# A change to a kernel

A Trainium2 kernel in raw Bass. Each change is traced through the code before it is run; then its result is given, and at the end why.

## The inputs

From the reference program:

~~~python
D_MODEL = 1024
BATCH = 1
SEQ = 512
DEPTH = 2
HEAD_DIM = 64
ROPE_DIM = HEAD_DIM // 4
ROPE_THETA = 500000.0
Q_BLOCK = 128
LN_EPS = 1e-5
DIFF_HEADS = 4
NSA_HEADS = 8
NSA_KV_HEADS = 2
NSA_CMP_LEN = 32
NSA_CMP_STRIDE = 16
NSA_CMP_HIDDEN = 256
NSA_SEL_LEN = 64
NSA_TOPK = 8
NSA_WINDOW = 512
NSA_Q_BLOCK = 64
NSA_N_BRANCH = 3
NSA_BIG = 1e4
NEG = -1e30
FOX_HEADS = D_MODEL // HEAD_DIM
FOX_WIDTH = FOX_HEADS * HEAD_DIM
D_FF = 4 * D_MODEL
ALPHA = (2 * DEPTH) ** 0.25
BETA = (8 * DEPTH) ** -0.25
N_EVEN = (DEPTH + 1) // 2
N_ODD = DEPTH // 2
DIFF_QK = DIFF_HEADS * 2 * HEAD_DIM
DIFF_V = DIFF_HEADS * 2 * HEAD_DIM
NSA_Q = NSA_HEADS * HEAD_DIM
NSA_KV = NSA_KV_HEADS * HEAD_DIM
EVEN_SPLITS = (DIFF_QK, DIFF_QK, DIFF_V, NSA_Q, NSA_KV, NSA_KV, NSA_KV, NSA_KV, NSA_KV, NSA_KV, NSA_HEADS * NSA_N_BRANCH)
EVEN_COLS = sum(EVEN_SPLITS)
EVEN_MIX = DIFF_V + NSA_Q
ODD_SPLITS = (FOX_WIDTH, FOX_WIDTH, FOX_WIDTH, FOX_HEADS)
ODD_COLS = sum(ODD_SPLITS)
DEPTH_2 = 1
def setup_inputs(seed=0):
    out = dict(first_inputs(seed))
    for name, value in second_inputs(seed + 1).items():
        if name != "x":
            out[name + "_2"] = value
    return out
def setup_inputs(seed=0):
    import zlib
    import numpy as np
    out = dict(_drawn_inputs(seed))
    spreads = {}
    factors = {'diff_subln': 23.651,
     'nsa_pe': 30.325,
     'nsa_cmp_b1': 56.516,
     'ctx_2': 8.0,
     'c_ctx_2': 8.0,
     'b_ada_2': 4.245,
     'ssd_conv_b_2': 8.0,
     'ssd_dt_bias_2': 3.251,
     'ssd_d_2': 35.161,
     'ssd_norm_w_2': 4.602,
     'pool_scale_2': 8.0,
     'ln1_b_2': 2.776,
     'ffn_conv_b_2': 8.0,
     'ln2_b_2': 2.852,
     'nsa_cmp_w1': 2.95}
    for name, (base, spread) in spreads.items():
        noise = np.random.default_rng([zlib.crc32(name.encode()), seed]).standard_normal(out[name].shape)
        drawn = base * np.exp(spread * noise) if base else spread * noise
        out[name] = __import__('jax').numpy.asarray(drawn.astype(out[name].dtype))
    for name, factor in factors.items():
        out[name] = (out[name] * factor).astype(out[name].dtype)
    return out
~~~

## The kernel

This version passes the check below. Parts that the changes do not touch are left out, as marked.

~~~python
import math
from contextlib import ExitStack
import numpy as np
import concourse.bass as bass
from concourse import mybir
F32 = mybir.dt.float32
F32R = mybir.dt.float32r
ALU = mybir.AluOpType
ACT = mybir.ActivationFunctionType
AX = mybir.AxisListType
P = 128
D = 1024
S = 512
TT = S // P
KT = D // P
HD = 64
# ... lines 17 to 21 left out
N_CMP = 31
# ... lines 23 to 33 left out
def shape_constants():
# ... lines 35 to 47 left out
    cmp_end = np.arange(N_CMP) * 16 + 31
# ... lines 49 to 64 left out
    parts = [("cos", cos), ("sin", sin), ("ident", np.eye(P)), ("swap", swap), ("causal", causal),
# ... lines 66 to 68 left out
    at, where = 0, {}
# ... lines 70 to 92 left out
class Stages:
    def __init__(self):
        self.total, self.base, self.before, self.own = {}, {}, {}, {}
    def add(self, stage, **counts):
        self.before[stage] = dict(self.total)
# ... lines 98 to 105 left out
def build(nc, A, out, debug=None):
# ... lines 107 to 151 left out
    SPLIT0, TILE0, at, tiles_at = {}, {}, 0, 0
    for stage, n, n_tiles in (("proj0", 24, 6), ("out0", 8, 6), ("mlp0", 64, 3), ("proj1", 28, 6), ("out1", 8, 6), ("mlp1", 64, 3), ("w_in", 20, 3), ("out2", 8, 6),
                              ("ffn2", 88, 2)):
        SPLIT0[stage], TILE0[stage] = at, tiles_at
        at, tiles_at = at + n, tiles_at + n_tiles
    FORGET = 1
    CONSTS = 2 * 16
    SMALL_INPUTS = 4 * 16
    GROUPS0 = ([("T", (0, 512), (("V", t, 0, 512), 1.0)) for t in range(TT)]
               + [("F", (m * P, m * P + P), (None, 1.0)) for m in range(4)]
               + [("F", (m * P, m * P + P), (None, -0.125)) for m in range(4)] * 2
               + [("F", (m * P, m * P + P), (("K", 4 + m) if m < 2 else None, 1.0)) for m in range(4)]
# ... lines 164 to 170 stand in the diff
        def sb(name, shape):
            return ctx.enter_context(nc.sbuf_tensor(name + "_sb", shape, F32))
        def pb(name):
            return ctx.enter_context(nc.psum_tensor(name, [P, 512], F32))
        def sem(name):
            return ctx.enter_context(nc.semaphore(name))
        X = sb("X", [P, TT, D])
        with ExitStack() as overlay:
            Hh, Hl, Wh, Wl, XTh, XTl, _, KSr, tabr = (overlay.enter_context(nc.sbuf_tensor(name, shape, F32R)) for name, shape in (
                ("hidden_high", [P, 16, S]), ("hidden_low", [P, 16, S]), ("weights_high", [P, 4, 1024]),
                ("weights_low", [P, 4, 1024]), ("xt_high", [P, KT, S]), ("xt_low", [P, KT, S]), ("under_raw", [P, KT, S]),
                ("staged_even", [P, 4, S]), ("table_rounded", [P, A["table"].shape[1]])))
        wide = sb("wide", [P, 32, S])
        SC = sb("SC", [P, 2, TT, S])
        PT = sb("PT", [P, TT, S])
        qb = sb("qb", [P, 2, S])
        kb = sb("kb", [P, 2, S])
        XT = sb("XT", [P, KT, S])
        ring = sb("ring", [P, 2, 4096])
        KS4 = sb("KS4", [P, 4, S])
        table = sb("table", [P, A["table"].shape[1]])
        raw = ring[:, 1, :].rearrange("p (s q n) -> p s q n", s=2, q=2)
        QT, KTT = wide[:, 0:8, :], wide[:, 8:16, :]
        x_raw = wide[:, 0:8, :]
        V = wide[:, 16:24, :].rearrange("p (t h) n -> p t (h n)", t=TT)
        O = wide[:, 24:32, :].rearrange("p (t h) n -> p t (h n)", t=TT)
        cols = sb("cols", [P, A["cols"].shape[1]])
        rows = sb("rows", [P, 2, D])
        stat = sb("stat", [P, TT, 2, 6])
        agg = sb("agg", [P, TT, 2])
        rstd = sb("rstd", [P, 4, TT])
        mnp, smp, rsp = (sb(name, [P, 2, TT, 2]) for name in ("mnp", "smp", "rsp"))
        og = sb("og", [P, TT, P])
        lamrow = og[:, 0:2, :].rearrange("p a (b n) -> p a b n", b=2)
        lam = sb("lam", [P, 8])
        gate = sb("gate", [P, TT, 24])
        w2 = sb("w2", [P, 2, 2, P])
        scratch = wide[:, 26:28, :].rearrange("p a b -> p (a b)")
        hc = scratch[:, 0:248].rearrange("p (a b) -> p a b", a=4)
        hc2 = scratch[:, 256:512].rearrange("p (a g n) -> p a g n", a=4, g=2)
        kcc = sb("kcc", [P, 2, 62])
# ... lines 212 to 217 stand in the diff
        bd = sb("bd", [P, 2, 256])
        poolw = sb("poolw", [P, 2, P])
        tks = sb("tks", [P, 160])
        ncs = sb("ncs", [P, TT, 16])
        ecs = sb("ecs", [P, TT, 16])
        nega = sb("nega", [16, 4])
        drow = sb("drow", [P, 8])
        ys = sb("ys", [P, 3, TT, 2])
        pcm = sb("pcm", [P, 2, 32])
# ... lines 227 to 233 stand in the diff
        G = [pb(f"G{i}") for i in range(4)]
        TR = [pb(f"TR{i}") for i in range(2)]
        OB = [pb(f"OB{i}") for i in range(2)]
        def tab(name, n=P):
            a, b = where[name]
            return table[0:n, a:b]
        act_buf = [tab("cos"), tab("sin")]
        ogf = og[:, :, :].rearrange("p a b -> p (a b)")
        ident = tab("ident")
        BANKS = [G, [TR[0], TR[1], OB[1], OB[0]]]
        FED = [TR, OB, G[0:2], G[2:4]]
# ... lines 245 to 253 left out
        act_out = sem("psum_emptied_by_scalar")
# ... lines 255 to 275 left out
        s_smalla = sem("scalar_small_steps")
# ... lines 277 to 344 left out
        def columns(stage, n):
            return slice(0, 8) if n >= {"proj1": 25, "w_in": 17}.get(stage, 1 << 30) else slice(0, 1024)
        def high_split(act, stage, n, i=0, first=False):
# ... lines 348 to 355 left out
            nc.scalar.activation(Wh[:, n % 4, c], raw_quarter(Q)[:, c], ACT.Copy).then_inc(w_hi, 1)
# ... lines 357 to 361 left out
        def turn_bank(t, h, stage=None):
            return G[2 * t + h] if stage == "x5" and t < 2 else (TR, OB)[t % 2][h]
# ... lines 364 to 373 left out
        C2 = dict(bada=16, dt_bias=80, a_log=81, fwd=82, bwd=83, conv=84, conv_b=108, norm=116, pool=120, ffn=122)
        def col(name, n=0, rows_=P):
            return cols2[0:rows_, C2[name] + n:C2[name] + n + 1]
        def tiles(a, b):
            return wide[:, a:b, :].rearrange("p a b -> p (a b)")
        xbcT, Z, Btok = wide[:, 0:8, :], wide[:, 11:15, :], wide[:, 15, :]
        CX = tiles(8, 11).rearrange("p (a b) -> p a b", b=CTX)
        STATE = wide[:, 8:10, :]
        CT = KS4[:, :, :].rearrange("p a (b n) -> p (a b) n", n=CTX)
        CTh, CTl = (Hl[:, a:a + 4, :].rearrange("p a (b n) -> p (a b) n", n=CTX) for a in (0, 4))
        fnetT, CXT = wide[:, 16:18, :], wide[:, 18:20, :]
        ctok = KS4[:, :, :].rearrange("p (t a) n -> p t (a n)", t=2)
        XW = wide[:, 20:24, :]
        Hn = O
        Hn1 = wide[:, 0:8, :].rearrange("p (t h) n -> p t (h n)", t=TT)
        XS, Y, FAB = wide[:, 24:28, :], wide[:, 28:32, :], wide[:, 28:32, :]
        XF, XB = wide[:, 0:4, :], wide[:, 16:20, :]
        MB = [PT, wide[:, 20:24, :]]
        def modulated(stage, t, h):
            return KS4[:, 2 * (t % 2) + h, :] if stage == "x4" else wide[:, 2 * t + h, :]
# ... lines 394 to 402 left out
        CR = rows[0:16, :, :].rearrange("p a b -> p (a b)")
# ... lines 404 to 406 left out
        def main_bank(n):
            return G[2 + n] if n < 2 else (TR + OB)[(n - 2) % 4]
# ... lines 409 to 411 left out
        SUMS = [wide[:, 15 + 16 * (m // 2), :] if m % 2 == 0 else KS4[:, m // 2, :] for m in range(4)]
        HALF = [x[:, :, :].rearrange("p a (b n) -> p (a b) n", b=2) for x in (Hh, Hl)]
        def up_bank(k):
            return (TR + OB)[k - 4] if 4 <= k < 8 else G[k % 4]
# ... lines 416 to 441 left out
        def fox_tensor(pe):
            def scores(n, t):
# ... lines 444 to 450 left out
                T_ = slice(t * P, (t + 1) * P)
                for i, (a, b) in enumerate(((x[:, 0, T_], x[:, 2, :]), (x[:, 0, T_], x[:, 3, :]), (x[:, 1, T_], x[:, 2, :]),
                                            (forget_ones, c))):
                    for e in range(2):
                        r = slice(e * HD, (e + 1) * HD)
# ... lines 456 to 460 left out
            def turn(n, k):
# ... lines 462 to 468 left out
                for x, e in enumerate(es):
                    for b in range(t + 1):
                        at = (x * (t + 1) + b) * P
                        mm = nc.tensor.transpose(TR[k % 2][:, at:at + P], pair_scores(n, e, t)[:, b * P:(b + 1) * P], ident)
                mm.then_inc(pair_turned, 1)
            def attended(n):
# ... lines 475 to 479 left out
                for b in range(TT):
                    for e in range(2):
                        c = (2 * n + e) * HD
                        mm = nc.tensor.matmul(OB[n % 2][e * HD:(e + 1) * HD, b * P:S], lhsT=V[:, b, c:c + HD], rhs=PTU[:, e, b, b * P:S],
# ... lines 484 to 501 left out
        def stage_high(act, n):
# ... lines 503 to 506 left out
            for x, src in ((0, QT), (2, KTT)):
                nc.scalar.activation(staged(n)[:, x, :], src[:, n, :], ACT.Copy).then_inc(staged_hi, 1)
        def fox_scalar(act):
            def exp(n, t):
                if n >= N_FOX:
                    return
                for e in range(2):
                    act.wait_ge(pair_least, 8 * n + 2 * t + e + 1)
                    p = pair_scores(n, e, t)
                    nc.scalar.activation(p, p, ACT.Exp, scale=-1.0, bias=mnp[:, n % 2, t, e:e + 1],
                                         accum_out=smp[:, n % 2, t, e:e + 1]).then_inc(pair_exp, 1)
            def scale(n):
                act.wait_ge(pair_rec, 4 * n + 4)
                for e in range(2):
                    p = pair_scores(n, e, 3)
                    nc.scalar.activation(p, p, ACT.Copy, scale=rsp[:, n % 2, 3, e:e + 1]).then_inc(pair_scaled_act, 1)
            def mixed_high(n):
# ... lines 524 to 526 left out
                nc.scalar.activation(mixed(n)[0], OB[n % 2][:, :], ACT.Copy).then_inc(mix_hi, 1)
# ... lines 528 to 540 left out
        def fox_vector(dve):
# ... lines 542 to 562 left out
            def mixed_low(n):
# ... lines 564 to 567 left out
                nc.vector.tensor_tensor(out=lo, in0=OB[n % 2][:, :], in1=hi, op=ALU.subtract).then_inc(mix_lo, 1)
# ... lines 569 to 615 left out
        def fox_rows(sp):
            sp.wait_ge(s_small, SMALL["fox"])
# ... lines 618 to 628 left out
        CMP_SLAB = [X[:, :, :].rearrange("p t n -> p (t n)"), ring[:, 1, :]]
# ... lines 630 to 659 left out
        def spread_bank(i):
            return OB[(i + 1) % 2]
        def even_bank(n):
            return OB[0 if n < N_DIFF else slot_of(n)[0] % 2]
        def even_tensor(pe, between):
# ... lines 665 to 680 left out
            def turn(n, k):
# ... lines 682 to 685 left out
                if t == "cmp":
                    pe.wait_ge(s_small, SMALL["pcmp"])
# ... lines 688 to 738 left out
            def spread(i):
                pe.wait_ge(even_roots, 1)
                if i == 0:
                    pe.wait_ge(s_small, SMALL["pcmp"])
# ... lines 743 to 779 left out
        def even_high(act, items):
            for j in items:
# ... lines 782 to 784 left out
                nc.scalar.activation(buf[:, at, :], src, ACT.Copy).then_inc(even_staged_hi, 1)
        def even_scalar(act, between):
# ... lines 787 to 794 left out
            def scale(n):
                act.wait_ge(even_rec, inverts_until(n, 2))
                for e in range(2):
                    p = pair_scores(n, e, 3)
                    nc.scalar.activation(p, p, ACT.Copy, scale=rsp[:, n % 2, 3, e:e + 1]).then_inc(even_scaled_act, 1)
            def use(n):
# ... lines 801 to 803 left out
                if n < N_DIFF:
                    nc.scalar.activation(wide[:, n, :], even_bank(n)[:, :], ACT.Copy).then_inc(even_used, 1)
# ... lines 806 to 808 left out
                elif slot_of(n)[1]:
                    nc.scalar.activation(mixed(4 + slot_of(n)[0])[0], even_bank(n)[:, :], ACT.Copy).then_inc(even_mix_hi, 1)
            def normed_high(i):
                act.wait_ge(even_normed, i + 1)
                nc.scalar.activation(mixed(i)[0], wide[:, 8 + i, :], ACT.Copy).then_inc(even_normed_hi, 1)
# ... lines 814 to 837 left out
        def even_vector(dve, between):
# ... lines 839 to 877 left out
            def copy(n, k):
# ... lines 879 to 881 left out
                if t == "cmp":
                    nc.vector.tensor_copy(wide[0:HD, 28 + es, :], TR[at % 2][0:HD, :]).then_inc(even_copied, 1)
# ... lines 884 to 896 left out
            def mixed_low(i):
                dve.wait_ge(even_mix_hi, i + 1)
                hi, lo = mixed(4 + i)
                nc.vector.tensor_tensor(out=lo, in0=OB[i % 2][:, :], in1=hi, op=ALU.subtract).then_inc(even_mix_lo, 1)
# ... lines 901 to 952 left out
        def even_gpsimd(gp):
# ... lines 954 to 966 left out
            def normed_low(i):
                gp.wait_ge(even_normed_hi, i + 1)
                hi, lo = mixed(i)
                tt(out=lo, in0=wide[:, 8 + i, :], in1=hi, op=ALU.subtract).then_inc(even_normed_lo, 1)
# ... lines 971 to 1141 left out
        def tensor_second(pe, stage_start, slab_wait, token_slab, token_slab_by_tile, normalized, first_quarters):
# ... lines 1143 to 1166 left out
            for n in range(2):
                main_product(n, slice(2 * P, S)).then_inc(quarters, 1)
# ... lines 1169 to 1341 left out
        def scalar_second(act, normalize):
            ac = nc.scalar.activation
            def modulated_high(stage, t, halves=(0, 1)):
                base = st(stage, "tr")
                scale0, shift0 = (8, 0) if stage == "x4" else (32, 24)
                for h in halves:
# ... lines 1348 to 1353 left out
                    for b in range(4):
                        f, c = 4 * h + b, slice(b * P, (b + 1) * P)
                        ac(y[:, c], turn_bank(t, h, stage)[:, c], ACT.Identity, scale=modc[:, scale0 + f:scale0 + f + 1],
                           bias=modc[:, shift0 + f:shift0 + f + 1]).then_inc(x_val, 1)
                    act.wait_ge(x_val, 4 * (X_HIGH[stage] - X_HIGH["x4"] + high_place(stage, t, h)))
                    ac(XTh[:, 4 * h:4 * h + 4, t * P:(t + 1) * P], y.rearrange("p (b c) -> p b c", b=4),
                       ACT.Copy).then_inc(xt_hi, 1)
# ... lines 1361 to 1527 left out
            def centre(m):
# ... lines 1529 to 1532 left out
                ac(SUMS[m % 4], up_bank(m)[:, :], ACT.Identity, scale=cols2[:, f + 4:f + 5], bias=cols2[:, f + 9:f + 10]).then_inc(act_out, 1)
            def gelu(p):
# ... lines 1535 to 1538 left out
            def high_hidden(p):
                if 0 <= p < 22:
# ... lines 1541 to 1543 left out
                    ac(hidden_both(HALF[0], p), SUMS[2 * (p % 2)].rearrange("p (a n) -> p a n", a=2), ACT.Copy).then_inc(hid_hi, 1)
# ... lines 1545 to 1563 left out
        def vector_second(dve, down_wait, layer_norm, first_half):
# ... lines 1565 to 1724 left out
            for b in range(4):
                dve.wait_ge(s_twoa, A2.of(f"ym{b}"))
                V2.do(f"yml{b}", stt(out=XTl[:, b, :], in0=(TR + OB)[b][:, :], scalar=col("norm", b), in1=XTh[:, b, :],
# ... lines 1728 to 1739 left out
            def modulated_second(t):
                dve.wait_ge(tr_ready, st("x5", "tr") + 2 * t + 2)
                y = modulated("x5", t, 1)
                for b in range(4):
                    f, c = 4 + b, slice(b * P, (b + 1) * P)
# ... lines 1745 to 1755 left out
            for m in range(0, 44, 2):
                for x, tap in enumerate((0, 1, 2, 3, 5, 6, 7, 8)):
                    for e in range(2):
                        if x == 0:
                            dve.wait_ge(act_out, a0 + m + e + 1)
# ... lines 1761 to 1763 left out
                        to = [slice(max(0, -d), n - max(0, d)) for d, n in ((dr, 8), (dc, GRID_W))]
                        of = [slice(max(0, d), n - max(0, -d)) for d, n in ((dr, 8), (dc, GRID_W))]
# ... lines 1766 to 1786 left out
        def _(sp):
# ... lines 1788 to 1810 left out
            sp.dma_start(cols[:, :], A["cols"]).then_inc(s_const, 16)
            sp.dma_start(X[:, :, :].rearrange("p t n -> p (t n)"), A["slabs"][0]).then_inc(slab_in[0], 16)
            def rope_partners(r):
                g = ROPED0[r][0]
                sp.wait_ge(act_out, st("proj0", "act") + g + 1)
# ... lines 1816 to 1819 left out
                for a in (0, 8, HD, HD + 8):
                    b = a + 8 if a % HD == 0 else a - 8
                    sp.dma_start(wide[b:b + 8, 30 + r % 2, :], wide[a:a + 8, 24 + r % 2, :]).then_inc(rope_moved[r % 2], 16)
            def shifted_copies():
                sp.wait_ge(act_out, st("proj0", "act") + 18)
# ... lines 1825 to 1846 left out
            sp.wait_ge(act_out, st("proj0", "act") + 24)
# ... lines 1848 to 1870 left out
        def _(gp):
            nc.gpsimd.memset(wide[:, 30:32, :], 0.0).then_inc(rope_zeroed, 1)
# ... lines 1873 to 1877 left out
            def gain_bias(n, gain, bias):
                if n:
                    gp.wait_ge(ln_dve, LN_PLACE[NORMS[n - 1], "bi", TT - 1])
                gp.dma_start(rows[:, 0, :], gain.partition_broadcast(P)).then_inc(gb_in, 16)
                gp.dma_start(rows[:, 1, :], bias.partition_broadcast(P)).then_inc(gb_in, 16)
            gp.wait_ge(s_const, CONSTS)
            for r, (g, *_) in enumerate(ROPED0):
                gp.wait_ge(act_out, st("proj0", "act") + g + 1)
                if r >= 2:
                    gp.wait_ge(rope_dve, 2 * (r - 2) + 2)
                nc.gpsimd.tensor_tensor(out=wide[:, 26 + r % 2, :], in0=wide[:, 24 + r % 2, :], in1=tab("cos"),
# ... lines 1889 to 1929 left out
        def _(pe):
            def slab_wait(s, pairs=0):
                pe.wait_ge(slab_in[s % 2], pairs * 16 + 16 * (s // 2 + 1))
            def stage_start(stage):
                a = st.before[stage].get("act", 0)
                v = st.before[stage].get("dve", 0)
                if a:
                    pe.wait_ge(act_out, a)
                if v:
                    pe.wait_ge(dve_out, v)
            def turn(stage, src, t):
                base = st(stage, "tr")
                for h in range(2):
# ... lines 1943 to 1946 left out
                    for b in range(4):
                        c = (4 * h + b) * P
                        mm = nc.tensor.transpose(turn_bank(t, h, stage)[:, b * P:(b + 1) * P], src[:, t, c:c + P], ident)
# ... lines 1950 to 1957 left out
            def first_quarters(before, tr_stage, stage, first_tile, outs):
                for t in range(first_tile, 2):
                    normalized(before, tr_stage, t)
                pe.wait_ge(act_out, st.before[stage]["act"])
                pe.wait_ge(tr_out, st(tr_stage, "tr") + 4)
                for c in (slice(0, 2 * P), slice(2 * P, S)):
# ... lines 1964 to 1981 left out
            def token_slab(stage, n0, banks, ready, width=512, between={}, feat=turned, unused=0, by_pairs=False):
                for p in range(4):
# ... lines 1984 to 1988 left out
                    for t, k in pairs:
                        if p == 0 and k == 0:
                            ready(t)
                        T_ = slice(t * P, (t + 1) * P)
# ... lines 1993 to 2001 left out
            def token_slab_by_tile(stage, n0, banks, feat, after, more=False):
                for t in range(TT):
                    T_ = slice(t * P, (t + 1) * P)
# ... lines 2005 to 2024 left out
            def ada_sums(part, j):
                pe.wait_ge(ada_steps, j * 8 + (32 * part + 8))
                for q in range(4):
                    mm = nc.tensor.matmul(OB[0][:, q:q + 1], lhsT=ogf[:, q * P:(q + 1) * P], rhs=ones[:, 0:1], start=True, stop=True)
                mm.then_inc(ada_cols, 1)
            def turn_context():
                pe.wait_ge(ln_norm, st("ln_ctx", "norm") + 2)
                pe.wait_ge(act_out, st("mlp1", "act") + 32)
                for b in range(KT):
                    for t in range(2):
                        mm = nc.tensor.transpose(G[b // 2][:, (b % 2) * CTX + t * P:(b % 2) * CTX + (t + 1) * P], ctok[:, t, b * P:(b + 1) * P], ident)
                    if b % 2:
                        mm.then_inc(tr_ready, 1)
            def mlp_products(stage, ada, after):
                Q, a, v, h = SPLIT0[stage], st(stage, "act"), st(stage, "dve"), st(stage, "hidden")
                for part, (up, down) in enumerate(PARTS[stage]):
                    if part:
                        pe.wait_ge(dve_out, v + 4)
                    def four(i, sum_behind=None, last_sum=True):
                        for m in range(4):
                            pe.wait_ge(w_lo, i * 4 + (Q + m + 1))
                            pe.wait_ge(act_out, i * 4 + (a + m - 3))
# ... lines 2047 to 2063 left out
                    for j in range(down - 4 * part):
# ... lines 2065 to 2069 left out
                        if j == (8 if part else 1):
                            pe.wait_ge(act_out, a)
# ... lines 2072 to 2076 left out
                        for k in range(2):
                            n = 2 * pair + k
                            pe.wait_ge(hidden, h + n + 1)
                            for t in range(TT):
                                T_ = slice(t * P, (t + 1) * P)
# ... lines 2082 to 2090 left out
            def bank_ready(g):
                if g >= 4:
                    pe.wait_ge(act_out, g - 3)
            def first_turned(k):
                pe.wait_ge(xt0_lo, k + 1)
                return turned(k)
            pe.wait_ge(rope_zeroed, 1)
            for _ in range(5):
                nc.tensor.matmul(OB[0][:, :], lhsT=wide[:, 30, 0:P], rhs=wide[:, 31, :], start=True, stop=True)
            for g in range(24):
                if GROUPS0[g][0] == "F":
                    bank_ready(g)
                    feature_tile("proj0", g, G[g % 4][:, :]).then_inc(quarters, 1)
                elif g % 4 == 0:
                    token_slab("proj0", g, G, lambda t: bank_ready(g + t), GROUPS0[g][1][1], feat=turned if g else first_turned)
# ... lines 2106 to 2123 stand in the diff
                pe.wait_ge(s_small_in, SMALL_INPUTS)
                for h in range(2):
                    nc.tensor.matmul(CB[:, 0:HD], lhsT=w2[:, 0, h, :], rhs=hc2[:, h, :, :].rearrange("p g n -> p (g n)"), start=(h == 0), stop=(h == 1))
                for h in range(2):
                    mm = nc.tensor.matmul(CB[0:HD, HD:P], lhsT=hc2[:, 2 + h, :, :].rearrange("p g n -> p (g n)"), rhs=w2[:, 1, h, 0:HD],
                                          start=(h == 0), stop=(h == 1))
                mm.then_inc(s_smallp, 1)
            def cmp_swap():
                pe.wait_ge(s_small, SMALL["kraw"])
                nc.tensor.matmul(CB[:, P:P + 62], lhsT=tab("swap"), rhs=kcc[:, 0, :], start=True, stop=True).then_inc(s_smallp, 1)
            def cmp_scores(x):
                pe.wait_ge(s_small, SMALL["krope"] + 2 * x)
                for i in range(2):
                    for t in range(TT):
                        c = i * 256 + t * HD
                        mm = nc.tensor.matmul(CB[:, c:c + 2 * N_CMP], lhsT=QT[:, 4 + 2 * x + i, t * P:(t + 1) * P],
# ... lines 2140 to 2154 left out
            for g in range(3, 16):
                pe.wait_ge(act_out, a0 + g - 2)
                feature_tile("proj1", FORGET + g, G[(g + 1) % 4][:, :]).then_inc(quarters, 1)
            for g in (16, 20):
                token_slab("proj1", FORGET + g, [G[(t + 1) % 4] for t in range(TT)], lambda t: pe.wait_ge(act_out, a0 + g + t - 2),
                           unused=3 if g == 20 else 0)
            pe.wait_ge(act_out, a0 + 25)
# ... lines 2162 to 2169 left out
        def _(act):
            def normalize(stage, src=X, dst=X, then=None, deferred=False):
# ... lines 2172 to 2174 left out
                def apply(t, dst, mark=""):
                    act.wait_ge(ln_dve, LN_PLACE[stage, "nm" + mark, t])
                    nc.scalar.activation(dst[:, t, :], src[:, t, :], ACT.Identity, scale=rstd[:, 2, t:t + 1],
                                         bias=rstd[:, 3, t:t + 1]).then_inc(ln_norm, 1)
# ... lines 2179 to 2188 left out
            def split_copy(stage, t):
                base = st(stage, "tr")
                for h in range(2):
                    act.wait_ge(tr_ready, base + 2 * t + h + 1)
                    nc.scalar.activation(XTh[:, 4 * h:4 * h + 4, t * P:(t + 1) * P], turn_bank(t, h)[:, :].rearrange("p (b c) -> p b c", b=4),
                                         ACT.Copy).then_inc(xt_hi, 1)
# ... lines 2195 to 2214 left out
            def modulate_context():
                act.wait_ge(s_two, V2.of("mod3"))
                act.wait_ge(tr_ready, st("x_ctx", "tr") + 4)
                for b in range(KT):
                    m = nc.scalar.activation(CT[:, b, :], G[b // 2][:, (b % 2) * CTX:(b % 2 + 1) * CTX], ACT.Identity,
                                             scale=modc[:, 56 + b:57 + b], bias=modc[:, 48 + b:49 + b])
                    if b % 2:
                        m.then_inc(tr_out, 1)
            def relu(stage, hooks={}):
                n, u = 0, 0
                q, a, h = st(stage, "quarters"), st(stage, "act"), st(stage, "hidden")
                def four(i, first=False):
                    for m in range(4):
# ... lines 2228 to 2232 left out
                        nc.scalar.activation(act_buf[m % 2], G[m][:, :], ACT.Relu).then_inc(act_out, 1)
                        act.wait_ge(act_out, i * 4 + (a + u + m + 1))
# ... lines 2235 to 2249 left out
            for n in range(4):
                act.wait_ge(xt_in[n], 16)
                for k in (2 * n, 2 * n + 1):
                    nc.scalar.activation(XTh[:, k, :], x_raw[:, k, :], ACT.Copy).then_inc(xt0_hi, 1)
# ... lines 2254 to 2256 left out
            for g in range(24):
# ... lines 2258 to 2261 left out
                if g == 8:
                    act.wait_ge(s_const, CONSTS)
                    act.wait_ge(s_small, SMALL["lam"])
                    nc.scalar.activation(lam[:, 2:4], lam[:, 0:2], ACT.Exp).then_inc(s_smalla, 1)
                if g == 20:
                    act.wait_ge(rope_dve, 2 * 5)
                    act.wait_ge(s_small, SMALL["windows"] + 2)
# ... lines 2269 to 2273 left out
                if dst is None:
# ... lines 2275 to 2277 left out
                    dst_ap, r = wide[:, 24 + r % 2, :], r + 1
                else:
                    dst_ap = KTT[:, dst[1], :] if dst[0] == "K" else V[:, dst[1], dst[2]:dst[3]]
                nc.scalar.activation(dst_ap, G[g % 4][:, 0:dst_ap.free_size()], ACT.Copy, scale=scale).then_inc(act_out, 1)
            act.wait_ge(act_out, 24)
            nc.scalar.activation(gate[:, :, :], V[:, :, 768:792], ACT.Exp, scale=-1.0).then_inc(s_smalla, 1)
            nc.scalar.activation(csil[:, 0, :, :].rearrange("p a k -> p (a k)"), cols2[:, 0:16], ACT.Exp, scale=-1.0).then_inc(s_smalla, 1)
            act.wait_ge(quarters, 24)
            act.wait_ge(rope_dve, 2 * len(ROPED0))
# ... lines 2287 to 2297 stand in the diff
            def cmp_exp():
                act.wait_ge(s_small, SMALL["scmp"])
                pcv = PC.rearrange("p i t g n -> p (i t g) n")[:, :, 0:N_CMP]
                nc.scalar.activation(pcv, pcv, ACT.Exp, scale=-1.0).then_inc(s_smalla, 1)
            even_scalar(act, {(1, 0): cmp_hidden_out, (1, 1): cmp_bias, (2, 0): cmp_tanh, (5, 0): cmp_exp})
            out_splits("out0", 2)
            norm_to_products("out0", "x1", "mlp0", True)
            relu("mlp0")
            norm_to_products("mlp0", "x2", "proj1", True)
            q0 = st("proj1", "quarters")
            act.wait_ge(quarters, q0 + FORGET)
            nc.scalar.activation(crow[:, 0, :], G[0][0:16, :], ACT.Identity, bias=cols[0:16, 4:5]).then_inc(act_out, 1)
            for g in range(24):
# ... lines 2311 to 2323 left out
                nc.scalar.activation(o, G[(g + 1) % 4][:, :], ACT.Copy, scale=sc_).then_inc(act_out, 1)
                if g == 0:
                    act.wait_ge(s_small, SMALL["fabs"])
                    nc.scalar.activation(crow[:, 2, :], crow[:, 1, :], ACT.Exp, scale=-1.0).then_inc(s_smalla, 1)
                elif g == 1:
                    act.wait_ge(s_smalla, SMALLA["fexp"])
                    nc.scalar.activation(crow[:, 1, :], crow[:, 2, :], ACT.Ln, bias=1.0).then_inc(s_smalla, 1)
                if g == 17:
                    act.wait_ge(act_out, st("proj1", "act") + 10)
                    stage_high(act, 0)
            act.wait_ge(quarters, q0 + 28)
            act.wait_ge(act_out, st("proj1", "act") + 25)
# ... lines 2336 to 2342 left out
        def _(dve):
            small = [0]
            def step(ins, wait=True):
                small[0] += 1
                ins.then_inc(s_small, 1)
                if wait:
                    dve.wait_ge(s_small, small[0])
            def mark(name, add=0):
                assert SMALL[name] == small[0] + add, (name, SMALL[name], small[0] + add)
# ... lines 2352 to 2381 left out
            def ada_move(part, j, less=0):
                dve.wait_ge(ada_cols, j + (4 * part + 1 - less))
                at = 48 + 4 * part if isinstance(j, int) and j - less == 3 else j * 4 + (12 * part - 4 * less)
                dst, bias = ((x[:, bass.ds(at + o, 4)] if not isinstance(at, int) else x[:, at + o:at + o + 4]) for x, o in ((modc, 0), (cols2, 16)))
                nc.vector.tensor_tensor(out=dst, in0=OB[0][:, 0:4], in1=bias, op=ALU.add).then_inc(ada_moved, 1)
# ... lines 2387 to 2408 left out
            def mlp(stage, alpha, ada, hooks={}):
                n, u = 0, 0
                q, h = st(stage, "quarters"), st(stage, "hidden")
                def four(part, i):
                    if not (isinstance(i, int) and (i == 0 or n == 0 and i < 3)):
                        ada_move(part, i, 1)
                    for m in range(4):
# ... lines 2416 to 2425 left out
                        at = bass.ds(i * 4 + m, 1) if not isinstance(i, int) else slice(4 * i + m, 4 * i + m + 1)
# ... lines 2427 to 2468 left out
            def layer_norm(stage, eps, src=X, residual_of=None, eps_then=None, hooks={}):
# ... lines 2470 to 2472 left out
                for op, t in LN_ORDER[stage][TT if started else 0:]:
# ... lines 2474 to 2502 left out
                    elif op == "ga":
# ... lines 2504 to 2507 left out
                        ins = nc.vector.scalar_tensor_tensor(out=X[:, t, :], in0=X[:, t, :], scalar=agg[:, t, 0:1], in1=rows[:, 0, :],
                                                             op0=ALU.subtract, op1=ALU.mult)
                    else:
                        own("ga", t)
                        dve.wait_ge(ln_std, scalar_place(stage, "root", t, ""))
                        ins = nc.vector.scalar_tensor_tensor(out=X[:, t, :], in0=X[:, t, :], scalar=r[:, 2, :], in1=rows[:, 1, :],
                                                             op0=ALU.mult, op1=ALU.add)
                    ins.then_inc(ln_dve, 1)
            for n in range(4):
                for k in (2 * n, 2 * n + 1):
                    dve.wait_ge(xt0_hi, k + 1)
                    nc.vector.tensor_tensor(out=XTl[:, k, :], in0=x_raw[:, k, :], in1=XTh[:, k, :], op=ALU.subtract).then_inc(xt0_lo, 1)
                if n < 3:
                    low_splits("proj0", range(n, n + 1))
# ... lines 2522 to 2532 stand in the diff
            step(nc.vector.tensor_tensor(out=lamrow[:, :, 0, :], in0=lamrow[:, :, 0, :], in1=lamrow[:, :, 1, :], op=ALU.mult))
            step(nc.vector.tensor_reduce(lam[:, 0:2], lamrow[:, :, 0, :], AX.X, ALU.add))
            mark("lam")
            step(nc.vector.tensor_scalar(cols[:, 37:38], cols[:, 37:38], 1.0 - LAM_INIT, None, ALU.mult))
            n = 9
            for r, (g, *dst) in enumerate(ROPED0):
                which, idx = dst
                if g == 18:
                    low_splits("proj0", range(n, 21))
                    n = 21
                    windows()
# ... lines 2544 to 2549 left out
                nc.vector.tensor_tensor(out=wide[:, 28 + r % 2, :], in0=wide[:, 30 + r % 2, :], in1=tab("sin"), op=ALU.mult).then_inc(rope_dve, 1)
                dve.wait_ge(rope_cos, r + 1)
                dve.wait_ge(rope_dve, 2 * r + 1)
                nc.vector.tensor_tensor(out=o, in0=wide[:, 26 + r % 2, :], in1=wide[:, 28 + r % 2, :], op=ALU.add).then_inc(rope_dve, 1)
            low_splits("proj0", range(n, 24))
            step(nc.vector.memset(PC, 0.0), wait=False)
            dve.wait_ge(rope_dve, 2 * len(ROPED0))
            step(nc.vector.memset(hc2, 0.0), wait=False)
            dve.wait_ge(s_smalla, 1)
            step(nc.vector.tensor_tensor(out=lam[:, 4:5], in0=lam[:, 3:4], in1=lam[:, 2:3], op=ALU.subtract))
            step(nc.vector.tensor_scalar(lam[:, 5:6], lam[:, 4:5], -LAM_INIT, None, ALU.add))
            x_ = hc[:, :, :].rearrange("p a b -> p (a b)")
# ... lines 2562 to 2564 left out
            pcv = PC.rearrange("p i t g n -> p (i t g) n")[:, :, 0:N_CMP]
            CB = OB[1]
            def gates():
                dve.wait_ge(s_smalla, SMALLA["silu"])
# ... lines 2569 to 2571 left out
                step(nc.vector.tensor_tensor(out=g, in0=g, in1=okt[:, :, 0:1].to_broadcast([P, TT, 8]), op=ALU.mult), wait=False)
# ... lines 2573 to 2576 left out
                step(nc.vector.tensor_tensor(out=cs_, in0=cc, in1=cols2[:, 0:16], op=ALU.mult), wait=False)
            def gelu_in():
                dve.wait_ge(act_out, 28)
                step(nc.vector.tensor_tensor(out=a_, in0=x_, in1=x_, op=ALU.mult))
                step(nc.vector.tensor_scalar(a_, a_, 0.044715, 1.0, ALU.mult, ALU.add))
                step(nc.vector.tensor_tensor(out=b_, in0=a_, in1=x_, op=ALU.mult), wait=False)
                mark("gelu_in")
            def gelu_out():
                dve.wait_ge(s_smalla, SMALLA["tanh"])
                step(nc.vector.tensor_scalar(a_, b_, 1.0, 0.5, ALU.add, ALU.mult))
                a4, x4 = a_.rearrange("p (m n) -> p m n", m=8), x_.rearrange("p (m n) -> p m n", m=8)
                step(nc.vector.tensor_tensor(out=hc2.rearrange("p a g n -> p (a g) n")[:, :, 0:N_CMP], in0=a4, in1=x4, op=ALU.mult), wait=False)
                mark("gelu")
            def keys_values():
                step(nc.vector.memset(kcc[:, 1, :], 0.0), wait=False)
                dve.wait_ge(s_smallp, 2)
                for g in range(2):
                    r = slice(g * 32, g * 32 + N_CMP)
                    step(nc.vector.tensor_copy(vcc[r, g * HD:(g + 1) * HD], CB[r, HD:P]), wait=False)
                step(nc.vector.tensor_copy(kcc[:, 0, :].rearrange("p (g n) -> p g n", g=2), CB[:, 0:HD].rearrange("p (g n) -> p g n", g=2)[:, :, 0:N_CMP]))
                mark("kraw")
                step(nc.vector.tensor_tensor(out=a_[:, 0:62], in0=kcc[:, 0, :], in1=tab("cmp_cos"), op=ALU.mult), wait=False)
            def key_rope():
                dve.wait_ge(s_smallp, 3)
                step(nc.vector.tensor_tensor(out=b_[:, 0:62], in0=CB[:, P:P + 62], in1=tab("cmp_sin"), op=ALU.mult))
                for g in range(2):
                    r, c = slice(g * HD, (g + 1) * HD), slice(g * N_CMP, (g + 1) * N_CMP)
                    step(nc.vector.tensor_tensor(out=kcc[r, 1, c], in0=a_[r, c], in1=b_[r, c], op=ALU.add), wait=False)
                mark("krope")
            def masked(x):
                dve.wait_ge(s_smallp, 4 + x)
                ps = CB[:, :].rearrange("p (i t c) -> p i t c", i=2, t=TT)
                for g in range(2):
                    step(nc.vector.tensor_tensor(out=PC[:, 2 * x:2 * x + 2, :, g, 0:N_CMP], in0=ps[:, :, :, g * N_CMP:(g + 1) * N_CMP],
                                                 in1=mkt.unsqueeze(1).to_broadcast([P, 2, TT, N_CMP]), op=ALU.add), wait=x + g == 2)
            def least_cmp():
                masked(1)
                step(nc.vector.tensor_reduce(pcm[:, 0, :], pcv, AX.X, ALU.min))
                step(nc.vector.tensor_tensor(out=pcv, in0=pcv, in1=pcm[:, 0, :].unsqueeze(2).to_broadcast([P, 32, N_CMP]), op=ALU.subtract), wait=False)
                mark("scmp")
            def scaled_cmp():
                dve.wait_ge(s_smalla, SMALLA["pexp"])
                step(nc.vector.tensor_reduce(pcm[:, 1, :], pcv, AX.X, ALU.add))
                step(nc.vector.reciprocal(pcm[:, 0, :], pcm[:, 1, :]))
                for g in range(2):
                    m = [pcm[:, x, :].rearrange("p (i t g) -> p i t g", i=4, t=TT)[:, :, :, g] for x in range(2)]
                    step(nc.vector.tensor_tensor(out=m[1], in0=m[0], in1=gate[:, :, 12 * g:12 * g + 12:3].rearrange("p t i -> p i t"), op=ALU.mult), wait=g == 1)
                step(nc.vector.tensor_tensor(out=pcv, in0=pcv, in1=pcm[:, 1, :].unsqueeze(2).to_broadcast([P, 32, N_CMP]), op=ALU.mult), wait=False)
                mark("pcmp")
            even_vector(dve, {(0, 1): gates, (2, 0): gelu_in, (2, 2): gelu_out, (3, 1): keys_values, (3, 2): key_rope,
# ... lines 2627 to 2633 left out
            dve.wait_ge(act_out, st("proj1", "act") + 1)
            step(nc.vector.tensor_scalar(crow[:, 2, :], crow[:, 0, :], -1.0, None, ALU.mult))
            step(nc.vector.tensor_tensor(out=crow[:, 1, :], in0=crow[:, 0, :], in1=crow[:, 2, :], op=ALU.max))
            mark("fabs")
            low_splits("proj1", range(4, 9))
            dve.wait_ge(s_smalla, SMALLA["fexp"])
            step(nc.vector.tensor_scalar(crow[:, 0, :], crow[:, 0, :], 0.0, None, ALU.min))
            dve.wait_ge(s_smalla, SMALLA["fexp"] + 1)
# ... lines 2642 to 2646 left out
            mark("fox")
# ... lines 2648 to 2682 left out
def kernel(**inputs):
# ... lines 2684 to 2704 left out
    cols = np.zeros((P, 38), np.float32)
    cols[:, 37] = a["diff_subln"][0]
    cols[:, 0:4] = a["nsa_cmp_b1"][0].reshape(4, P).T
    cols[0:16, 4] = a["fox_f_bias"][0]
    cols[:, 5:37] = a["nsa_pe"][0].reshape(2 * 16, P).T
# ... lines 2710 to 2741 left out
    arrays = {"x_features": x_features, "slabs": np.stack(slabs), "chunks": np.stack(chunks), "cols": cols, "table": table,
# ... lines 2743 to 2746 left out
    A = {n: nc.dram_tensor(n, v.shape, F32, kind="ExternalInput").ap() for n, v in arrays.items()}
# ... lines 2748 to 2752 left out
~~~

## The check

Each version is built for the chip and then run in the instruction-level simulator with its race detector on. The run must end, and the outputs must be finite and agree with the reference within bounds. A version can fail by a data race, a semaphore race, a deadlock, NaN or inf, wrong values, a read of memory that it has not written, or a refusal by the build. The simulator fills memory that was never written with NaN and refuses most reads of bytes that still belong to an earlier tile.

## Change 1, to the kernel above

~~~diff
--- before.py
+++ after.py
@@ -164,7 +164,7 @@
                + [("T", (0, 280), (("V", t, 512, 792), 1.0)) for t in range(TT)])
     ROPED0 = ([(4 + g, "k", g) for g in range(4)] + [(8 + g, "q", g) for g in range(8)]
               + [(18, "k", 6), (19, "k", 7)])
-    SMALL = dict(lam=2, windows=5, gelu_in=20, gelu=22, kraw=26, krope=30, scmp=36, pcmp=41, fabs=43, fox=48)
+    SMALL = dict(lam=2, windows=7, gelu_in=22, gelu=24, kraw=28, krope=32, scmp=38, pcmp=43, fabs=45, fox=50)
     SMALLA = dict(silu=3, hid=4, tanh=5, pexp=6, fexp=7)
     ctx = ExitStack()
     with ctx:
@@ -212,6 +212,7 @@
         vcc = sb("vcc", [HD, P])
         crow = rows[0:16, :, :].rearrange("p a (b n) -> p (a b) n", n=S)
         ones = sb("ones", [P, P])
+        fold = sb("fold", [P, HD])
         cols2 = sb("cols2", [P, A["cols2"].shape[1]])
         modc = sb("modc", [P, 64])
         csil = sb("csil", [P, 2, 2, KT])
@@ -227,7 +228,7 @@
         rmsq = sb("rmsq", [P, 2, 16])
         PC = wide[:, 12:14, :].rearrange("p a b -> p (a b)").rearrange("p (i t g n) -> p i t g n", i=4, t=TT, g=2)
         def WIN(j):
-            return rows[:, :, :].rearrange("p a b -> p (a b)")[:, j * 992:(j + 1) * 992].rearrange("p (m g n) -> p m g n", m=16, g=2)
+            return rows[:, :, :].rearrange("p a b -> p (a b)")[:, j * 1024:(j + 1) * 1024].rearrange("p (m g n) -> p m g n", m=16, g=2)
         def raw_windows(j):
             a = KS4[:, 2 * j, 0:1]
             return bass.AP(tensor=a.tensor, offset=a.offset, ap=[list(a.ap[0]), [2, 16], [S, 2], [16, N_CMP]])
@@ -2106,18 +2107,19 @@
             pe.wait_ge(act_out, 24)
             pe.wait_ge(s_const, CONSTS)
             CB = OB[1]
-            hid = wide[0:62, 28, :]
+            hid = wide[:, 28, :]
             def cmp_hidden(j):
                 pe.wait_ge(s_small, SMALL["windows"] + j + 1)
                 slab_wait(SLAB["cmp"][0] + j)
                 for m in range(16):
-                    mm = nc.tensor.matmul(CB[0:62, j * 256:(j + 1) * 256], lhsT=WIN(j)[:, m, :, :].rearrange("p g n -> p (g n)"),
-                                          rhs=CMP_SLAB[j][:, m * 256:(m + 1) * 256], start=(m == 0), stop=(m == 15))
+                    r = m % 2 * HD
+                    mm = nc.tensor.matmul(CB[r:r + HD, j * 256:(j + 1) * 256], lhsT=WIN(j)[:, m, :, :].rearrange("p g n -> p (g n)"),
+                                          rhs=CMP_SLAB[j][:, m * 256:(m + 1) * 256], start=(m < 2), stop=(m >= 14))
                 mm.then_inc(quarters, 4)
             def cmp_turn():
                 pe.wait_ge(s_smalla, SMALLA["hid"])
                 for n in range(4):
-                    mm = nc.tensor.transpose(CB[:, n * 62:(n + 1) * 62], hid[:, n * P:(n + 1) * P], ident[0:62, 0:62])
+                    mm = nc.tensor.matmul(CB[:, n * HD:(n + 1) * HD], lhsT=hid[:, n * P:(n + 1) * P], rhs=fold[:, :], start=True, stop=True)
                 mm.then_inc(s_smallp, 1)
             def cmp_keys_values():
                 pe.wait_ge(s_small, SMALL["gelu"])
@@ -2287,11 +2289,12 @@
             even_high(act, staging_of(1))
             def cmp_hidden_out():
                 act.wait_ge(quarters, st("cmp", "quarters") + 8)
-                nc.scalar.activation(wide[0:62, 28, :], OB[1][0:62, :], ACT.Copy).then_inc(s_smalla, 1)
+                nc.scalar.activation(wide[:, 28, :], OB[1][:, :], ACT.Copy).then_inc(s_smalla, 1)
             def cmp_bias():
                 act.wait_ge(s_smallp, 1)
                 for n in range(4):
-                    nc.scalar.activation(hc[:, n, :], OB[1][:, n * 62:(n + 1) * 62], ACT.Identity, bias=cols[:, n:n + 1]).then_inc(act_out, 1)
+                    nc.scalar.activation(hc[:, n, :].rearrange("p (g n) -> p g n", g=2),
+                                         OB[1][:, n * HD:(n + 1) * HD].rearrange("p (g n) -> p g n", g=2)[:, :, 0:N_CMP], ACT.Identity, bias=cols[:, n:n + 1]).then_inc(act_out, 1)
             def cmp_tanh():
                 act.wait_ge(s_small, SMALL["gelu_in"])
                 nc.scalar.activation(scratch[:, 768:1016], scratch[:, 768:1016], ACT.Tanh, scale=math.sqrt(2 / math.pi)).then_inc(s_smalla, 1)
@@ -2522,11 +2525,13 @@
             def windows():
                 step(nc.vector.memset(ones[:, :], 1.0), wait=False)
                 step(nc.vector.memset(vcc[:, :], 0.0), wait=False)
+                step(nc.vector.memset(rows[:, :, :].rearrange("p a (b n) -> p (a b) n", n=32)[:, :, N_CMP:32], 0.0), wait=False)
+                step(nc.vector.tensor_tensor(out=fold[:, :], in0=ident[:, 0:HD], in1=ident[:, HD:P], op=ALU.add), wait=False)
                 mark("windows")
                 dve.wait_ge(cmp_in, 128)
                 for j in range(2):
                     pe_ = cols[:, 5 + 16 * j:21 + 16 * j].unsqueeze(2).unsqueeze(3).to_broadcast([P, 16, 2, N_CMP])
-                    step(nc.vector.tensor_tensor(out=WIN(j), in0=raw_windows(j), in1=pe_, op=ALU.add), wait=False)
+                    step(nc.vector.tensor_tensor(out=WIN(j)[:, :, :, 0:N_CMP], in0=raw_windows(j), in1=pe_, op=ALU.add), wait=False)
             low_splits("proj0", range(3, 9))
             dve.wait_ge(s_const, CONSTS)
             dve.wait_ge(s_small_in, SMALL_INPUTS)
~~~

### Trace

1. The hunks in order.
   - `SMALL`: every threshold from `windows` on rises by 2.
   - New SBUF tensor `fold`, [128, 64] F32.
   - `WIN(j)`: stride 992 becomes 1024 in `rows`, so a (m, g) group has 32 columns.
   - PE: `hid` is all 128 partitions of `wide[:, 28, :]`. `cmp_hidden` writes `CB[r:r+HD]`, with r alternating 0 and 64, in bank OB[1]. `cmp_turn` is four matmuls against `fold`, 64 columns apart.
   - ACT: `cmp_hidden_out` copies 128 partitions. `cmp_bias` reads 31 of each 32 columns.
   - DVE: two added steps (memset of `rows` column 31, `fold`), and WIN writes restricted to 0:31.

2. `SMALL` against the steps. `lam` takes 2, the `cols[:, 37:38]` step makes 3, `ones` 4, `vcc` 5, the `rows` memset 6, `fold` 7. `mark("windows")` needs 7, which holds. WIN(0) is then 8 and WIN(1) 9. Everything later shifts by exactly 2: gelu_in 20 to 22, gelu 24, kraw 28, krope 32, scmp 38, pcmp 43, fabs 45, fox 50. The printed PE, ACT and SP waits on `s_small` go through names: `SMALL["windows"] + j + 1` gives 8 and 9, and ACT at g == 20 waits for 9. `SMALLA` keeps its count: lam exp 1, gate 2, csil 3, hid 4, tanh 5. No ACT step was added.

3. Space. `fold` adds 256 bytes per partition. The widths of `table` and `cols2` are in left-out lines, so no total can be formed. X, the large working tensors and `rows` come to 16 + 64 + 16 + 16 + 16 + 32 + 8 + 8 = 176 KiB, and the small tensors are a few KiB each. `fold` comes after the tensors that lie over the F32R overlay (`wide` to `table`), so their alignment with Hh, Wh, XTh and so on does not move.

4. The geometry of WIN. `rows` holds 2048 floats. WIN(1) spans 1024 to 2047, inside it. Shape: 16 × 2 × 32 = 1024. The memset views `rows` as 64 groups of 32 and takes column 31 of each: elements 31, 63, ..., 2047. WIN(0) has groups 0 to 31 and WIN(1) groups 32 to 63, so each (m, g) gets its padding column zeroed. The add writes [P, 16, 2, 31]. `raw_windows(j)` has [2,16],[S,2],[16,31] and `pe_` broadcasts to the same shape. The input already had three free dimensions, and the output has no more.

5. Does PE read an unwritten column of WIN? `lhsT=WIN(j)[:, m]` is 64 contiguous columns, 31 and 63 among them. The memset is step 6 and PE waits for at least 8. The Vector queue is strict FIFO per the Trainium skill's TensorE page, and every step up to 8 is an increment attached to its instruction, so 8 cannot be reached without step 6.

6. Do memset and WIN writes need a wait between them? They are `wait=False` on the same engine and interleave in address range, but no element is shared: column 31 against 0:31. Steps 4 to 7 touch `ones`, `vcc`, `rows`, `fold`, with no read of a neighbour's result. `fold` reads `ident`, which is behind `dve.wait_ge(s_const, CONSTS)` just ahead of the small work. Its two inputs both start at partition 0, so no quadrant mismatch arises.

7. Could the memset or the longer WIN(1) hit another user of `rows`? New elements are 1984 to 2047, plus an earlier write time, before `dve.wait_ge(cmp_in, 128)`. `gain_bias` loads `rows[:, 0, :]` and `rows[:, 1, :]` whole. WIN(1) already occupied 992 to 1983, inside that second row, so whatever wait orders the load behind cmp_hidden's last read covers the tail as well, because the final m = 15 slice ends the read. The gpsimd call site itself is left out. `lamrow` is in `og`, not in `rows`, and the `crow` writes belong to proj1.

8. The product loop by hand, j = 0. m = 0: r = 0, start True, `CB[0:64, 0:256]`. m = 1: r = 64, start True, `CB[64:128, 0:256]`. m = 7: r = 64, start False, stop False, accumulates. m = 14: r = 0, stop. m = 15: r = 64, stop, then quarters += 4. Does the second start clear the first half's bits? By the Trainium skill's PSUM page, a start clears the 2 KiB bank across only the quadrants written: m = 0 takes quadrants 0 and 1, m = 1 takes 2 and 3. The open groups share no quadrant. For j = 1 the starts at m = 0 and 1 clear bits over columns 0:256 too, but j = 0 has finished and the data stay.

9. Are these operands legal? The output starts at partitions 0 or 64 with M = 64, a column tile position. K is 128 in both, so the row tile is the same, and different column tiles may use one bank together. N is 256. The increment rides on m = 15 alone, although m = 14 finishes the lower half. Matmuls complete in program order by the TensorE page, so the count also covers m = 14.

10. Is anyone else in quadrants 2 and 3 of OB[1]? That area is new in this stage. The warm-up products use OB[0]. `even_bank(n)` is OB[0] for `n < N_DIFF`; the hooks sit at items 1 and 2. The later CB products already write 128 partitions (`CB[:, 0:HD]`). ACT's `OB[1][:, :]` read follows quarters + 8, and PE's next CB write waits for `SMALLA["hid"]` = 4, the read's own increment. No pair of engines overlaps there. The read covers columns 0:512 on partitions 0:128, all written by j = 0 and 1.

11. The write to `wide[:, 28, :]`, partitions 62 to 127. The rope adds read `wide[:, 28 + r % 2]` over 128 partitions; ACT has `act.wait_ge(rope_dve, 2 * len(ROPED0))` ahead, so they are done. `scratch` is tiles 26 and 27 only. The later cmp copies touch `wide[0:HD, 28 + es, :]`, partitions 0 to 63, ordered as before. Whether a left-out line puts anything into 64:128 of tile 28 in this interval is not visible. No printed line does.

12. `cmp_turn` values. lhsT is `hid[:, n*128:...]`, [128, 128]; rhs is `fold`, [128, 64]. fold[p, c] is 1 at p = c from the first half of the identity and at p = c + 64 from the second. The output [f, c] = hid[c, f] + hid[c + 64, f], the sum of even m and odd m, transposed. For n = 3 it writes columns 192:256. `fold` is step 7, under the earlier wait for at least 8. All operands are F32 in SBUF.

13. `cmp_bias`. The output hc[:, n, :] has 62 columns, viewed [P, 2, 31]. The input has 64 columns, viewed [P, 2, 32] and cut to 31. Shapes agree, and column g·32 + i goes to g·31 + i, the same order as the old 62. Padding columns are dropped. The `act_out` increments stay 4, so `gelu_in`'s wait for 28 stands. The `hc2` layout is untouched, with its own zeroed column 31.

14. Weighing. Counts, accumulation groups, padding and folding all agree, and no printed line shows an unordered pair. The riskiest new access is the ACT write to the upper partitions of `wide[:, 28, :]`; against printed users it is closed by `act.wait_ge(rope_dve, 2 * len(ROPED0))`. What remains is an unseen user of that half-tile or an unseen order on `rows`. The forecast is that the version passes.

Verdict before the run: it passes the check (chance of passing: 87 in 100).

### Result

The version passed the check. It also gave the right result on a Trainium2 chip.

## Why change 1 passed

A near version failed with a data race:

~~~text
PsumBankConflict: PSUM bank conflict (core 0): PE WRITE(OB1) and the earlier PE WRITE(OB1) both use PSUM bank 7, partitions 0-31, and nothing orders them: the earlier instruction is PE instruction #700 and engine PE is only synchronized with PE instructions through #690. PSUM collision: two Tensor Engine matmuls from different row tiles (stationary operands at SBUF partitions 0 and 64, tiling mode 64x128) write the same PSUM bank quadrant (partitions 0-127 and 0-127) without ordering. The PE array runs different row tiles of one tiling mode concurrently; on trn2 this is NRT error 1004 (PSUM_COLLISION) at 4 or more fp32 columns per matmul and silently wrong sums at 1-2 columns.
[cut]
~~~

From that version to this one:

~~~diff
--- before.py
+++ after.py
@@ -165,5 +165,5 @@
     ROPED0 = ([(4 + g, "k", g) for g in range(4)] + [(8 + g, "q", g) for g in range(8)]
               + [(18, "k", 6), (19, "k", 7)])
-    SMALL = dict(lam=2, windows=6, gelu_in=21, gelu=23, kraw=27, krope=31, scmp=37, pcmp=42, fabs=44, fox=49)
+    SMALL = dict(lam=2, windows=7, gelu_in=22, gelu=24, kraw=28, krope=32, scmp=38, pcmp=43, fabs=45, fox=50)
     SMALLA = dict(silu=3, hid=4, tanh=5, pexp=6, fexp=7)
     ctx = ExitStack()
@@ -213,4 +213,5 @@
         crow = rows[0:16, :, :].rearrange("p a (b n) -> p (a b) n", n=S)
         ones = sb("ones", [P, P])
+        fold = sb("fold", [P, HD])
         cols2 = sb("cols2", [P, A["cols2"].shape[1]])
         modc = sb("modc", [P, 64])
@@ -2119,8 +2120,5 @@
                 pe.wait_ge(s_smalla, SMALLA["hid"])
                 for n in range(4):
-                    for x in range(2):
-                        r = slice(x * HD, (x + 1) * HD)
-                        mm = nc.tensor.matmul(CB[:, n * HD:(n + 1) * HD], lhsT=hid[r, n * P:(n + 1) * P], rhs=ident[r, r],
-                                              start=(x == 0), stop=(x == 1))
+                    mm = nc.tensor.matmul(CB[:, n * HD:(n + 1) * HD], lhsT=hid[:, n * P:(n + 1) * P], rhs=fold[:, :], start=True, stop=True)
                 mm.then_inc(s_smallp, 1)
             def cmp_keys_values():
@@ -2529,4 +2527,5 @@
                 step(nc.vector.memset(vcc[:, :], 0.0), wait=False)
                 step(nc.vector.memset(rows[:, :, :].rearrange("p a (b n) -> p (a b) n", n=32)[:, :, N_CMP:32], 0.0), wait=False)
+                step(nc.vector.tensor_tensor(out=fold[:, :], in0=ident[:, 0:HD], in1=ident[:, HD:P], op=ALU.add), wait=False)
                 mark("windows")
                 dve.wait_ge(cmp_in, 128)
~~~

The easiest place to break was `cmp_turn`. The hidden sums lie in two halves of `wide[:, 28, :]`, even `m` at partitions 0 to 63 and odd `m` at 64 to 127, and they must be added. The passing version does this in one matmul per `n`: `lhsT=hid[:, n * P:(n + 1) * P]`, `rhs=fold[:, :]`, `start=True, stop=True`. Its contraction spans all 128 partitions, so there is only one row tile. `fold` holds the identity's two halves summed, so the matmul adds the halves itself.

The near version contracted `hid[r, ...]` with `ident[r, r]` for `x` = 0 and 1, both into `CB[:, n * HD:(n + 1) * HD]`. Its message names stationary operands at partitions 0 and 64, mode 64x128, writing one bank of OB1 unordered. It does not index the source lines, but in the shown diff these are the likely pair. The deciding rule is in the PSUM page and the message: different row tiles of one tiling mode must not write one bank and quadrant together. Queue order between matmuls does not order them. The message gives error 1004 at 4 or more columns, and here there are 64. The near version on a chip: not run.

`cmp_hidden` is safe differently: its `lhsT` has all 128 partitions, and only the output partitions (column tiles) alternate.

The trace in hindsight. The forecast was right. Step 12 has the deciding shapes, `[128, 128]` against `[128, 64]`, and the right sum, but it never asks about row tiles. Only step 9 does, for `cmp_hidden`. Step 3 is false in "the small tensors are a few KiB each": `ones` is 512 bytes and `lam` 32 bytes. Step 10 is false in "the hooks sit at items 1 and 2": printed hooks also stand at `(3, 1)`, `(3, 2)` and `(5, 0)`. Step 7 is false where it puts the old WIN(1), elements 992 to 1983, inside the second row: that row starts at element 1024, so 992 to 1023 lay in `rows[:, 0, :]`. The added tail, 1984 to 2047, does lie in the second row. Steps 7 and 11 rested partly on left-out lines, for the later load of `rows` and the upper half of tile 28. The pass settles both doubts for the checker, and the chip result was also right.

To carry over. When a contraction is split by partition halves into one PSUM region, check where each stationary operand starts: different row tiles of one tiling mode may not write one bank and quadrant unordered, even within one accumulation group on one queue. Splitting the output partitions, with all 128 contracted, uses column tiles, which may share a bank.
